# A change to a kernel

A Trainium2 kernel in raw Bass. Each change is traced through the code before it is run; then its result is given, and at the end why.

## The inputs

From the reference program:

~~~python
D_MODEL = 2048
BATCH = 1
SEQ = 256
DEPTH = 1
DEC_BATCH = 8
DEC_SEQ = 4
PAST_LEN = 256
PAGE_SIZE = 128
GDN_HEADS = 8
GDN_DK = 128
GDN_DV = 128
GDN_CONV = 4
GDN_CHUNK = 64
GDN_QK_W = GDN_HEADS * GDN_DK
GDN_V_W = GDN_HEADS * GDN_DV
DSA_HEADS = 8
DSA_KV_HEADS = 2
DSA_HEAD_DIM = 128
IDX_HEADS = 8
IDX_DIM = 64
IDX_SCALE = IDX_HEADS ** -0.5 * IDX_DIM ** -0.5
DSA_TOPK = 256
Q_BLOCK = 128
ROPE_THETA = 500000.0
ROPE_FRACTION = 4
D_FF = 5632
FFN_CONV = 3
NORM_EPS = 1e-6
kernel_name = "hybrid_gdn_dsa_convffn_decode_step"
~~~

The reference program's inputs, by name, type and shape:

~~~text
x_prompt: float32 [1, 256, 2048]
x_sample: float32 [8, 4, 2048]
c_prompt: float32 [1, 2048]
c_sample: float32 [8, 2048]
cache_k: float32 [1, 20, 128, 2, 128]
cache_v: float32 [1, 20, 128, 2, 128]
cache_idx_k: float32 [1, 20, 128, 64]
page_table: int32 [8, 2]
state_gdn: float32 [1, 8, 8, 128, 128]
state_gdn_conv: float32 [1, 8, 3, 3072]
state_ffn_conv: float32 [1, 8, 2, 11264]
w_ada: float32 [1, 2048, 12288]
b_ada: float32 [1, 12288]
g_norm1: float32 [1, 2048]
w_in: float32 [1, 2048, 10328]
w_gdn_conv: float32 [1, 4, 3072]
a_log: float32 [1, 8]
dt_bias: float32 [1, 8]
g_gdn_norm: float32 [1, 128]
w_gdn_out: float32 [1, 1024, 2048]
w_dsa_out: float32 [1, 1024, 2048]
w_o: float32 [1, 2048, 2048]
g_norm2: float32 [1, 2048]
w_up: float32 [1, 2048, 11264]
w_ffn_conv: float32 [1, 3, 11264]
b_ffn_conv: float32 [1, 11264]
w_down: float32 [1, 5632, 2048]
g_final: float32 [2048]
~~~

## The kernel

This version passes the check below. Parts that the changes do not touch are left out, as marked.

~~~python
from contextlib import ExitStack
import numpy as np
import concourse.bass as bass
from concourse import mybir
P = 128
D_MODEL, SEQ, DB, TS = 2048, 256, 8, 4
PAGE, PAST, NPOOL = 128, 256, 20
H, DK, CONV = 8, 128, 4
QH, KV, HD = 8, 2, 128
IH, ID = 8, 64
D_FF, FCONV = 5632, 3
ROPE_THETA, EPS = 500000.0, 1e-6
NS = DB * TS
N = SEQ + NS
NC = 1 + DB
NCP = NC + NC % 2
# ... lines 17 to 21 left out
QKV_T, Z_T, DSA_T = 3 * H, H, 16
# ... lines 23 to 26 left out
LV = 7
L_S = PAST + TS
TOPK_P, TOPK_S = min(256, SEQ // 4), min(256, L_S // 4)
IDX_SCALE = IH ** -0.5 * ID ** -0.5
NEG_MASK, NEG_TAKEN, BIG = -2.0e38, -3.0e38, 1.0e30
# ... lines 32 to 42 left out
PHASES = [("ada1", 2 * KT // CT * (KT // KS)), ("small", KT // KS), ("dsa", DSA_T // CT * (KT // KS)), ("z", Z_T // CT * (KT // KS)),
# ... lines 44 to 58 left out
UNITS = KV + QH
# ... lines 60 to 64 left out
def in_slot(j):
    n, s = divmod(j, KT // KS)
    if N_DSA <= n < N_Z:
        return BASE["dsa"] + D_ORDER[n - N_DSA] * (KT // KS) + s
# ... lines 69 to 78 left out
TB = 4
# ... lines 80 to 82 left out
TURN_COL = 4 * P - CT * TB * NCP
# ... lines 84 to 94 left out
    total, at, gaps = sum(w[k] for k in FILL), 0, [[] for _ in range(NPOS)]
# ... lines 96 to 104 left out
def mix_slot(j):
    kind, i = KIND[j]
    if kind == "A":
        return BASE["ada2"] + TB * (KT // KS) * (i // KT) + i % KT // KS
# ... lines 109 to 133 left out
def constants():
    f = np.float32
    c = {}
    c["ident"] = np.eye(P, dtype=f)
    c["ones"] = np.ones((P, P), f)
    j, i = np.meshgrid(np.arange(P), np.arange(P), indexing="ij")
    c["neg"] = np.where(i >= j, 0.0, -BIG).astype(f)
    c["lev"] = np.stack([((i >> (l + 1)) == (j >> (l + 1))) & (((i >> l) & 1) == 1) & (((j >> l) & 1) == 0)
                         for l in range(LV)], 1).astype(f)
    hj, js, hi_, is_ = j // NS, j % NS, i // NS, i % NS
    same = (hj == hi_) & (js % DB == is_ % DB)
    tj, ti = js // DB, is_ // DB
# ... lines 146 to 154 stand in the diff
    rot_m = np.zeros((P, 2, P), f)
    for n, d in enumerate((HD, ID)):
        rot = d // 4
        half = rot // 2
        inv = (f(ROPE_THETA) ** (-np.arange(half, dtype=f) * f(2.0 / rot))).astype(f)
        ang = (pos[None, :] * inv[:, None]).astype(f)
        cos, sin = np.cos(ang).astype(f), np.sin(ang).astype(f)
# ... lines 162 to 164 left out
            tab[o:o + half, 2 * n + 1] = tab[o + half:o + rot, 2 * n + 1] = sin
            for a in range(half):
                rot_m[o + half + a, n, o + a] = -1.0
                rot_m[o + a, n, o + half + a] = 1.0
    c["rope"], c["rotm"] = tab, rot_m
# ... lines 170 to 189 stand in the diff
DEAD = ("rope", "rotm", "causal", "causal_s")
def decoder_step(nc, A, O):
    f32, f32r, i32 = mybir.dt.float32, mybir.dt.float32r, mybir.dt.int32
    ALU, ACT, AX = mybir.AluOpType, mybir.ActivationFunctionType, mybir.AxisListType
    ds = bass.ds
    ctx = ExitStack()
    with ctx:
        base0 = ((nc.sbuf_base + 31) // 32) * 32
        class Place:
            def __init__(self, at):
                self.at = at
            def take(self, name, shape, dt=f32):
                size = 4 * int(np.prod(shape[1:]))
                t = nc.alloc_sbuf_tensor_at(name, shape, dt, offset=self.at)
                self.at += (size + 31) // 32 * 32
                return t
        fixed = Place(base0)
        consts_at = fixed.at
        consts = fixed.take("consts", [P, sum(CONST_SIZE.values())])
        cv, off = {}, 0
        for name, size in CONST_SIZE.items():
            if name == DEAD[0]:
                dead_at = (consts_at + 4 * off + 31) // 32 * 32
                dead_end = consts_at + 4 * (off + sum(CONST_SIZE[d] for d in DEAD))
            cv[name] = consts[:, off:off + size]
            off += size
# ... lines 216 to 222 stand in the diff
        causal_s, sel, eps_c, one_c = cv["causal_s"], cv["sel"], cv["eps"], cv["one"]
        vec = fixed.take("vec", [P, V_ALL])
        ada = fixed.take("ada", [P, 6 * KT, NC])
        c_f = fixed.take("c_f", [P, KT, NCP])
        ptab = fixed.take("ptab", [1, DB * (PAST // PAGE)], i32)
# ... lines 228 to 262 left out
        dsa = pl.take("dsa", [P, DSA_T, N])
        small_at = pl.at
        ikk = pl.take("ikk", [P, N])
        sm_iw = pl.take("sm_iw", [H, N])
# ... lines 267 to 269 left out
        ip = Place(in_at)
        ccx = ip.take("ccx", [P, QKV_T, NS])
        ctmp = ip.take("ctmp", [P, QKV_T, DB])
        wk_s = Place(ip.at).take("wk_s", [P, L_S])
        wsel = Place(ip.at + 4 * 272).take("wsel", [P, 2, P])
        ctl = ip.take("ctl", [P, QKV_T, HI_S])
        cpt = ip.take("cpt", [P, QKV_T, CONV - 1])
        ik_c = Place(ip.at).take("ik_c", [P, DB // 2, L_S])
        cy = ip.take("cy", [P, 2, CT, N])
        rt = ip.take("rt", [P, CT, N])
        bias_p = ip.take("bias_p", [P, P + SEQ])
        bias_s = ip.take("bias_s", [P, L_S])
        s_p = ip.take("s_p", [P, P + SEQ])
        s_s = ip.take("s_s", [P, L_S])
        p_t = ip.take("p_t", [P, 3, P])
        stat = ip.take("stat", [P, 4, 3])
        vtok = ip.take("vtok", [P, 2, KV * HD])
        vtok_s = ip.take("vtok_s", [P, KV * HD])
        pn = ip.take("pn", [P, NS])
        pn_t = ip.take("pn_t", [P, P])
        o_n = ip.take("o_n", [P, 2, P])
# ... lines 291 to 307 stand in the diff
        sm_b = zp.take("sm_b", [H, N])
        sm_t = zp.take("sm_t", [H, 2, N])
        rel = zp.take("rel", [P, 4, SEQ])
# ... lines 311 to 317 stand in the diff
        hs = Place(ht_at).take("hs", [P, KT, NS])
        np_.at += 4 * HB * N
        hf = np_.take("hf", [P, HB, SEQ])
        amul = np_.take("amul", [P, KT, NC])
        gp = Place(ring_at + 2 * 4 * KS * CT * P)
# ... lines 323 to 331 left out
        sqs = sq_.take("sqs", [P, 2 * H, NS])
# ... lines 333 to 335 left out
        rows_q = Place(gq.at).take("rows_q", [H, 4, H, NS])
# ... lines 337 to 387 left out
        hcx = fh.take("hcx", [P, 2 * FT, NS])
        htmp = Place(ht_at).take("htmp", [P, 2 * FT, DB])
        for q_ in (pl, gq, tp, fh):
            assert q_.at <= nc.sbuf_usable_end, (q_.at, nc.sbuf_usable_end)
        bank = [ctx.enter_context(nc.psum_tensor(f"bank{i}", [P, 512], f32)) for i in range(8)]
# ... lines 393 to 415 left out
        G = {n: sem("gdn_" + n) for n in (
            "pe rq tr sq ssq ln rowm e dec kend nv t bt xs us s1c r1 o rs on ot og oh ol spout").split()}
        Q = {n: sem("quad_" + n) for n in "pe kqv e dec nv t bt xs ksc r us o rs on up og oh ol".split()}
        sin, sout = [sem("quad_sin0"), sem("quad_sin1")], [sem("quad_sout0"), sem("quad_sout1")]
        g_steps = ["bc", "kt", "vt"] + [f"{n}{l}" for l in range(LV) for n in ("x", "dt")] + ["u0", "s1", "ks", "u1", "s2"]
# ... lines 421 to 424 left out
        X = {n: sem("dsa_" + n) for n in (
            "load raw rot rotd v l8 iwt iwd sw idx rel acc iqm sidx srel ssc newk ikl kvl vt vtd clr qm "
# ... lines 427 to 490 left out
        def _(sp):
# ... lines 492 to 498 left out
            def load_four(r, use, at, k):
                sp.wait_ge(raw_free[r], use + 1)
                sp.dma_start(raw_m[r], A["stream"][ds(at, TB, step=KT // KS), :, k * CT * P:(k + 1) * CT * P].rearrange("s p n -> p s n")).then_inc(raw_in[r], 16)
# ... lines 502 to 509 left out
            def gather_kv(k):
# ... lines 511 to 513 left out
                sp.dma_start(v_c[:, b, g, :],
                              A["cv"][ds(pid, 1), :, :].rearrange("s p n -> (s p) n")).then_inc(X["kvl"], 16)
# ... lines 516 to 597 left out
        def _(act):
# ... lines 599 to 773 left out
            for n in range(1, N_IN + 1):
# ... lines 775 to 779 left out
                elif n - 1 < N_QKV or n == N_IN:
                    if n - 1 == N_Z:
                        act.wait_ge(X["acc"], 2 * IH)
# ... lines 783 to 789 left out
                if n == 2:
                    act.wait_ge(X["iwt"], 1)
                    A_(iw_t[:, :, :].rearrange("p c n -> p (c n)"), bank[6][:, 0:2 * IH], ACT.Copy, scale=IDX_SCALE)
                    A_(iwc[:, :], bank[6][:, 2 * IH:2 * IH + 2], ACT.Copy, scale=IDX_SCALE).then_inc(X["iwd"], 1)
                if n == 3:
                    rows_b()
                if n == 4:
                    act.wait_ge(X["rotd"], 3)
                    for s_ in range(2):
                        act.dma_start(iq_sw[ID * s_:ID * (s_ + 1), :, :],
                                      dsa[ID * (1 - s_):ID * (2 - s_), 12:12 + IH // 2, SEQ:]).then_inc(X["sw"], 16)
                    act.dma_start(O["ik"], ikk[0:ID, :]).then_inc(out_done, 16)
                if n == 5:
# ... lines 803 to 805 left out
                    A_(vtok_s[0:NS, :], bank[5][0:NS, 0:KV * HD], ACT.Copy).then_inc(X["vtd"], 1)
                    act.wait_ge(X["rotd"], 4)
                    act.dma_start(O["k"], dsa[:, QH:QH + KV, :].rearrange("p k n -> p (k n)")).then_inc(out_done, 16)
                    act.dma_start(O["v"], dsa[:, QH + KV:QH + 2 * KV, :].rearrange("p k n -> p (k n)")).then_inc(out_done, 16)
# ... lines 810 to 823 left out
                if n == 7:
                    for s_ in range(2):
                        act.wait_ge(X["sidx"], s_ + 1)
                        A_(rel_s[:, s_, :], bank[6 + s_][:, 0:L_S], ACT.Relu).then_inc(X["srel"], 1)
# ... lines 828 to 858 left out
            def pair_act(u, k):
# ... lines 860 to 862 left out
                if k in range(2, 2 + 2 * LV, 2):
                    l = (k - 2) // 2
                    act.wait_ge(G["pe"], g_pe(u, f"x{l}"))
                    if l == 0:
                        act.wait_ge(G["bt"], LV * u + 2)
# ... lines 868 to 1041 left out
        def _(dve):
            V = nc.vector
            T_, S_, STT, CP = V.tensor_tensor, V.tensor_scalar, V.scalar_tensor_tensor, V.tensor_copy
            row = lambda a: a.rearrange("p k n -> p (k n)")
            def cond_copy(n):
# ... lines 1047 to 1049 left out
                CP(cond_2[n % 2][:, :], bank[2 * (n % 2)][:, 0:CT * P]).then_inc(cond_cp, 1)
# ... lines 1051 to 1066 left out
            def scale_x(q):
                xq = x[:, 4 * q:4 * q + 4, :]
                T_(xq, xq, bank[7][:, 0:N].unsqueeze(1).to_broadcast([P, 4, N]), ALU.mult).then_inc(xr_ready, 1)
# ... lines 1070 to 1117 left out
            of_b16 = lambda a: a.unsqueeze(2).to_broadcast([P, KT, TS, DB])
            def second_scale():
                STT(amul[:, :, :], ada[:, 4 * KT:5 * KT, :], 1.0, vec[:, V_G2:V_G2 + KT].unsqueeze(2).to_broadcast([P, KT, NC]), ALU.add, ALU.mult)
                dve.drain()
            def second_samples(ks, count):
                T_(hs_p[:, ks, :], hs[:, ks, :], bank[7][:, SEQ:N].unsqueeze(1).to_broadcast([P, count, NS]), ALU.mult)
                dve.drain()
                sh = ada[:, 3 * KT + ks.start:3 * KT + ks.stop, 1:NC].unsqueeze(2).to_broadcast([P, count, TS, DB])
# ... lines 1126 to 1133 left out
            def second_norm():
                ka, kb = slice(0, 4), slice(4, KT)
# ... lines 1136 to 1152 left out
            bc4 = lambda a, s: a.to_broadcast(s)
            def cos_part(n):
# ... lines 1155 to 1160 left out
                if n == 0:
                    CP(sm_a[:, :], bank[1][0:H, 0:N])
                    CP(sm_b[:, :], bank[1][32:32 + H, 0:N])
                    CP(sm_iw[:, :], bank[1][64:64 + H, 0:N])
# ... lines 1165 to 1177 left out
            def rows_part():
                dve.wait_ge(row_act, 1)
                STT(sm_t[:, 1, :], sm_t[:, 0, :], 0.0, sm_a[:, :], ALU.max, ALU.add)
                S_(sm_b[:, :], sm_b[:, :], 1.0, None, ALU.add)
                dve.drain()
                V.memset(sm_t[:, 0, :], 1.0)
                S_(sm_t[:, 1, :], sm_t[:, 1, :], heads_v[:, 0:1], -1.0, ALU.mult, ALU.mult)
                V.reciprocal(rows[:, 1, :], sm_b[:, :])
                dve.drain()
                for c in range(2):
                    V.tensor_tensor_scan(rows[:, 0, c * P:(c + 1) * P], sm_t[:, 0, 0:P], sm_t[:, 1, c * P:(c + 1) * P], 0.0,
                                         ALU.mult, ALU.add)
                CP(rows[:, 0, SEQ:SEQ + DB], sm_t[:, 1, SEQ:SEQ + DB])
                for t in range(1, TS):
# ... lines 1192 to 1195 left out
                for c in range(2):
                    S_(rows[:, 3, c * P:(c + 1) * P], rows[:, 0, c * P:(c + 1) * P], rows[:, 0, (c + 1) * P - 1:(c + 1) * P], None, ALU.subtract)
                T_(rows[:, 3, SEQ:].rearrange("p (t b) -> p t b", b=DB), rows[:, 0, SEQ:].rearrange("p (t b) -> p t b", b=DB),
                   rows[:, 0, N - DB:N].unsqueeze(1).to_broadcast([H, TS, DB]), ALU.subtract).then_inc(row_dve, 1)
            def accumulate(m):
                dve.wait_ge(X["rel"], m + 1)
                c, h_ = divmod(m, IH)
                out_ = sc_p[:, 0:P] if c == 0 else sc_p[:, P:]
                in_, w_ = rel[:, m % 4, 0:P if c == 0 else SEQ], iw_t[:, c, h_:h_ + 1]
                if h_ == 0:
                    S_(out_, in_, w_, None, ALU.mult)
                else:
                    STT(out_, in_, w_, out_, ALU.mult, ALU.add)
                dve.drain()
# ... lines 1210 to 1223 stand in the diff
                for s_, w_, t8 in which:
                    V.max(out=t8, in_=w_ if r else s_)
                dve.drain()
                for s_, w_, t8 in which:
                    V.match_replace(out=w_, in_to_replace=t8, in_values=w_ if r else s_, imm_value=NEG_TAKEN)
# ... lines 1229 to 1235 left out
            def prompt_bias():
                T_(wk_p[:, :], wk_p[:, :], sc_p[:, :], ALU.not_equal)
                dve.drain()
                S_(sc_p[:, 0:P], causal[:, 0, 0:P], 0.0, None, ALU.is_gt)
                S_(sc_p[:, P:], causal[:, 1, :], 0.0, None, ALU.is_gt)
                dve.drain()
                T_(wk_p[:, :], wk_p[:, :], sc_p[:, :], ALU.mult)
                dve.drain()
                S_(bias_p[:, :], wk_p[:, :], BIG, -BIG, ALU.mult, ALU.add)
                dve.drain()
            def sample_bias():
                s_, w_, t8 = sets[2]
                V.max(out=t8, in_=w_)
                dve.drain()
                V.memset(t8[:, TOPK_S - TOPK_P:], -NEG_TAKEN)
                dve.drain()
                V.match_replace(out=w_, in_to_replace=t8, in_values=w_, imm_value=NEG_TAKEN)
# ... lines 1253 to 1255 left out
                S_(s_, causal_s, 0.0, None, ALU.is_gt)
                dve.drain()
                T_(w_, w_, s_, ALU.mult)
                dve.drain()
                S_(bias_s[:, :], w_, BIG, -BIG, ALU.mult, ALU.add)
# ... lines 1261 to 1268 stand in the diff
                dve.wait_ge(X["s"], u + 1)
                if u < KV:
                    T_(s_s[:, :], bank[4][:, 0:L_S], bias_s[:, :], ALU.add)
                    dve.drain()
                    V.tensor_reduce(stat[:, 2, 2:3], s_s[:, :], AX.X, ALU.max)
                    dve.drain()
                    S_(stat[:, 0, 2:3], stat[:, 2, 2:3], -(HD ** -0.5), None, ALU.mult)
# ... lines 1276 to 1278 left out
                    T_(pn[:, :].rearrange("p (t b) -> p t b", b=DB), s_s[:, PAST:].unsqueeze(2).to_broadcast([P, TS, DB]),
                       cv["pnm"].rearrange("p (t b) -> p t b", b=DB), ALU.mult)
# ... lines 1281 to 1285 left out
                V.tensor_reduce(stat[:, 2, 0:1], s_p[:, 0:P], AX.X, ALU.max)
                V.tensor_reduce(stat[:, 2, 1:2], s_p[:, P:], AX.X, ALU.max)
                dve.drain()
                S_(stat[:, 0, 0:2], stat[:, 2, 0:2], -(HD ** -0.5), None, ALU.mult)
                dve.drain()
# ... lines 1291 to 1300 stand in the diff
            def out_part(u):
                dve.wait_ge(X["o"], u + 1)
                if u < KV:
                    V.reciprocal(stat[:, 3, 2:3], stat[:, 1, 2:3])
                    dve.drain()
                    S_(o_n[:, 0, :], bank[6][:, 0:P], stat[:, 3, 2:3], None, ALU.mult)
                else:
                    V.reciprocal(stat[:, 3, 0:2], stat[:, 1, 0:2])
                    dve.drain()
                    for c in range(2):
                        S_(o_n[:, c, :], bank[6][:, c * P:(c + 1) * P], stat[:, 3, c:c + 1], None, ALU.mult)
                dve.drain()
                dve.sem_inc(X["on"], 1)
            def keep_part(u):
                dve.wait_ge(X["ot"], u + 1)
                if u < KV:
                    ps = bank[7][:, 0:P].rearrange("p (h n) -> p h n", h=hg_)
                    hi_ = do_r[:, hg_ * u:hg_ * (u + 1), SEQ:]
                    CP(hi_, ps)
# ... lines 1320 to 1322 left out
                else:
                    h = u - KV
                    CP(do_r[:, h, 0:SEQ], bank[7][:, 0:SEQ])
# ... lines 1326 to 1329 left out
            def history():
                dve.wait_ge(const_in, 80)
                h0, h1, h2 = (ccx[:, :, m * DB:(m + 1) * DB] for m in range(CONV - 1))
                wq = lambda w_: vec[:, V_WC + w_ * QKV_T:V_WC + (w_ + 1) * QKV_T].unsqueeze(2).to_broadcast([P, QKV_T, DB])
# ... lines 1334 to 1367 left out
            def sample_rows():
                dve.wait_ge(row_act, 2)
                for m in range(4):
                    T_(rows_q[:, m, :, :], rows[:, m, SEQ:].unsqueeze(1).to_broadcast([H, H, NS]),
                       sel[0:H, :].unsqueeze(2).to_broadcast([H, H, NS]), ALU.mult)
                for c in range(2):
                    S_(em[:, c, :], sel[0:H, :], rows[:, 2, c * P + P - 1:c * P + P], None, ALU.mult)
                dve.drain()
                dve.sem_inc(G["rq"], 1)
            def head_rows(u):
                for hh in range(2):
                    last = S_(rows_m[:, hh, :], rows[:, 0, 0:SEQ], sel[0:H, 2 * u + hh:2 * u + hh + 1], None, ALU.mult)
                last.then_inc(G["rowm"], 1)
            def first_tables():
                dve.wait_ge(G["tr"], 1)
                CP(tb[:, 0:4, :].rearrange("p m n -> p (m n)"), bank[6][:, 0:4 * NT])
                CP(eend[:, :], bank[6][:, P:P + H * DB + 2 * H])
                CP(rows[:, 3, 0:SEQ], rows_q[:, 0, :, :].rearrange("p h n -> p (h n)"))
                dve.drain()
                head_rows(0)
                S_(tb[:, T_NE, :], tb[:, T_E, :], -1.0, None, ALU.mult)
                for s in range(2):
                    S_(fb[:, s, :], cv["bcol"], t_q(T_F, s), None, ALU.mult)
                dve.drain()
            def last_tables():
                dve.wait_ge(G["ln"], 1)
                T_(tb[:, T_D, :], ik_t[:, :], tb[:, T_B, :], ALU.mult)
                S_(tb[:, T_C, :], tb[:, T_C, :], DK ** -0.5, None, ALU.mult)
                dve.drain()
            def mix_clear():
                V.memset(bank[2][:, 0:CT * P], 0.0).then_inc(cond_cp, 1)
# ... lines 1399 to 1410 stand in the diff
            dve.sem_inc(conv_z, 1)
            sin_part(0)
            cos_part(1)
            rows_part()
            sin_part(1)
# ... lines 1416 to 1422 stand in the diff
            accumulate(0)
            accumulate(1)
            sin_part(3)
            for m in range(2, IH):
                accumulate(m)
            for m in range(KV):
                CP(kt_c[:, :, m, PAST:L_S], dsa[:, QH + m, SEQ:].rearrange("p (t b) -> p b t", b=DB))
            dve.drain()
            dve.sem_inc(X["newk"], 1)
            accumulate(IH)
            accumulate(IH + 1)
            dve.wait_ge(X["sw"], 32)
            for u in range(2):
                pr = slice(ID * u, ID * (u + 1))
                CP(ik_c[pr, :, PAST:L_S], ikk[pr, SEQ:].rearrange("p (t q u) -> p q u t", q=DB // 2, u=2)[:, :, u, :])
                iqm_half(u)
                accumulate(IH + 2 + 2 * u)
                accumulate(IH + 3 + 2 * u)
            dve.drain()
            dve.sem_inc(X["iqm"], 1)
            accumulate(2 * IH - 2)
            accumulate(2 * IH - 1)
# ... lines 1445 to 1457 left out
            T_(sc_s[:, :], bank[6][:, 0:L_S], causal_s, ALU.min)
# ... lines 1459 to 1493 left out
            def mix_copy(g):
# ... lines 1495 to 1497 left out
                CP(cond_t[:, :], bank[2][:, 0:CT * P]).then_inc(cond_cp, 1)
            def mix_bias(g):
                t = 2 * KT + CT * TB * g
                qc = lambda a: a.rearrange("p (q c) n -> p q c n", c=CT)
                dve.wait_ge(cond_done, 2 * KT // CT + g + 1)
                T_(qc(ada[:, t:t + CT * TB, :]),
                   bank[7][:, TURN_COL:TURN_COL + CT * TB * NCP].rearrange("p (c q n) -> p q c n", c=CT, q=TB)[:, :, :, 0:NC],
                   qc(vec[:, V_BADA + t:V_BADA + t + CT * TB].unsqueeze(2).to_broadcast([P, CT * TB, NC])), ALU.add).then_inc(ada_free, 1)
# ... lines 1506 to 1514 left out
            def pair_scale(u):
                dve.wait_ge(G["rs"], u + 1)
                for ch in range(4):
                    S_(o_t[:, ch, :], o_t[:, ch, :], rsq[:, ch:ch + 1], t_p(T_C, u, ch), ALU.mult, ALU.mult)
# ... lines 1519 to 1531 left out
            def level_mask(l):
                T_(bt[:, l % 2, :, :], ch4(bank[6][:, :]), lev[:, l, :].unsqueeze(1).to_broadcast([P, 4, P]), ALU.mult).then_inc(G["bt"], 1)
            def pair_dve(u, k):
                if k == 0:
                    dve.wait_ge(G["pe"], g_pe(u, "bc"))
                    for ch in range(4):
                        last = STT(dec[:, ch, :], bank[3][:, ch * P:(ch + 1) * P], t_p(T_GC, u, ch), cv["neg"], ALU.subtract, ALU.min)
                    last.then_inc(G["e"], 1)
                    dve.wait_ge(G["pe"], g_pe(u, "kt"))
                    for ch in range(4):
                        last = S_(kend[:, ch, :], bank[4][:, ch * P:(ch + 1) * P], t_p(T_F, u, ch), None, ALU.mult)
# ... lines 1543 to 1572 left out
                if k == 17:
                    dve.wait_ge(G["pe"], g_pe(u, "s1"))
                    CP(st_p[:, :, :].rearrange("p h n -> p (h n)"), bank[3][:, 0:2 * P]).then_inc(G["s1c"], 1)
# ... lines 1576 to 1602 left out
            def quad_dve(s, k):
                col = lambda m: bank[7][:, m * P:(m + 1) * P]
                if k == 0:
                    dve.wait_ge(Q["pe"], q_pe(s, "kt"))
                    STT(e_s[:, :], col(0), t_q(T_GC, s), cv["neg_s"], ALU.subtract, ALU.min).then_inc(Q["e"], 1)
# ... lines 1608 to 1615 left out
                    T_(bt_s[:, :, :], col(1).unsqueeze(1).to_broadcast([P, 2, P]), lev_s, ALU.mult).then_inc(Q["bt"], 1)
                if k == 1:
                    dve.wait_ge(Q["pe"], q_pe(s, "vt"))
                    S_(nv_s[:, :], col(0), t_q(T_N, s), None, ALU.mult).then_inc(Q["nv"], 1)
# ... lines 1620 to 1626 left out
                if k == 9:
                    dve.wait_ge(Q["pe"], q_pe(s, "kss", 3))
                    CP(ks_c[:, :, :].rearrange("p m n -> p (m n)"), bank[7][:, 0:2 * P]).then_inc(Q["ksc"], 1)
# ... lines 1630 to 1636 left out
                if k == 14:
                    dve.wait_ge(Q["rs"], s + 1)
                    S_(o_s[:, :], o_s[:, :], rsq_s[:, :], t_q(T_C, s), ALU.mult, ALU.mult).then_inc(Q["on"], 1)
# ... lines 1640 to 1784 left out
        def _(pe):
            MM = nc.tensor.matmul
            row = lambda a: a.rearrange("p k n -> p (k n)")
            def tr(out, in_, n):
                return nc.tensor.transpose(out, in_, ident[0:n, 0:n])
# ... lines 1790 to 1792 left out
            def cond(n, s_):
# ... lines 1794 to 1797 left out
                for k in range(KS):
                    last = MM(bank[2 * (n % 2)][32 * k:32 * k + NCP, 0:CT * P], c_f[:, s_ * KS + k, :], raw[r][:, k, :],
                              start=(s_ == 0), stop=(s_ == KT // KS - 1))
                last.then_inc(raw_free[r], 1)
            def cond_four(j, g, k):
# ... lines 1803 to 1806 left out
                for q in range(TB):
                    last = MM(bank[2][32 * q:32 * q + NCP, 0:CT * P], c_f[:, k, :], raw_m[r][:, q, :], start=(k == 0), stop=(k == KT - 1))
                last.then_inc(raw_free[r], 1)
            def turn(n):
# ... lines 1811 to 1814 left out
                for c in range(CT):
                    last = MM(bank[2 * bs + 1][:, (2 * c + q) * NCP:(2 * c + q + 1) * NCP], cond_2[n % 2][:, c * P:(c + 1) * P],
                              cv["fold1"], start=True, stop=True)
# ... lines 1818 to 1853 left out
            def norm_part(n, s_):
                pe.wait_ge(sq_ready, 4 + (n - 1) * KT + s_ + 1)
                MM(bank[7][:, 0:N], ones, sq[:, s_ % 2, :], start=(s_ == 0), stop=(s_ == KT - 1)).then_inc(sq_used, 1)
# ... lines 1857 to 1859 left out
            def first_sum(q):
                pe.wait_ge(sq_sum, q + 1)
                last = MM(bank[7][:, 0:N], ones, sq1[:, 4 * q, :], start=(q == 0), stop=(q == 3))
# ... lines 1863 to 1881 left out
                    ins = MM(bank[4 + c][:, 0:N], rotm[:, kind, :], rt[:, c, :], start=True, stop=True)
                ins.then_inc(X["rot"], 1)
            def weights_t():
                pe.wait_ge(X["l8"], 1)
# ... lines 1886 to 1892 stand in the diff
                pe.wait_ge(X["v"], 1)
                pe.wait_ge(X["rotd"], 4)
                for c in range(2):
                    for m in range(KV):
                        tr(bank[4][:, (c * KV + m) * P:(c * KV + m + 1) * P], dsa[:, QH + KV + m, c * P:(c + 1) * P], P)
                for m in range(KV):
                    ins = tr(bank[5][0:NS, m * P:(m + 1) * P], dsa[:, QH + KV + m, SEQ:], P)
                ins.then_inc(X["vt"], 1)
            def index_unit(m):
# ... lines 1902 to 1906 left out
                c, h_ = divmod(m, IH)
                pr = slice(ID * (h_ % 2), ID * (h_ % 2) + ID)
                w_ = P if c == 0 else SEQ
                MM(bank[6 + m % 2][:, 0:w_], dsa[pr, 12 + h_ // 2, c * P:(c + 1) * P], ikk[pr, 0:w_],
                   start=True, stop=True).then_inc(X["idx"], 1)
            def index_samples():
                pe.wait_ge(X["rel"], 2 * IH)
# ... lines 1914 to 1922 stand in the diff
                for hg in range(2):
                    ins = MM(bank[6][:, 0:L_S], wsel[:, hg, :], rel_s[:, hg, :], start=(hg == 0), stop=(hg == 1))
                ins.then_inc(X["ssc"], 1)
            def unit_scores(u):
                if u < KV:
                    pe.wait_ge(X["qm"], u + 1)
# ... lines 1929 to 1937 stand in the diff
                    MM(bank[4][:, 0:P], dsa[:, h, 0:P], kt_h[:, 0:P], start=True, stop=True)
                    ins = MM(bank[4][:, P:P + SEQ], dsa[:, h, P:SEQ], kt_h[:, 0:SEQ], start=True, stop=True)
                ins.then_inc(X["s"], 1)
            def unit_turn(u):
                pe.wait_ge(X["p"], u + 1)
                if u < KV:
                    pe.wait_ge(X["pn"], u + 1)
                    for g in range(2):
                        tr(bank[5][:, g * P:(g + 1) * P], s_s[:, g * P:(g + 1) * P], P)
                    ins = tr(bank[5][0:NS, 2 * P:3 * P], pn[:, :], P)
                else:
                    for c in range(3):
                        ins = tr(bank[5][:, c * P:(c + 1) * P], s_p[:, c * P:(c + 1) * P], P)
                ins.then_inc(X["pt"], 1)
            def unit_values(u):
# ... lines 1953 to 1962 stand in the diff
                    vt = lambda c: vtok[:, c, kv * HD:(kv + 1) * HD]
                    pe.wait_ge(X["pts"], h + 1)
                    MM(bank[6][:, 0:P], p_t[:, 0, :], vt(0), start=True, stop=True)
                    MM(bank[6][:, P:2 * P], p_t[:, 1, :], vt(0), start=True, stop=False)
                    ins = MM(bank[6][:, P:2 * P], p_t[:, 2, :], vt(1), start=False, stop=True)
                ins.then_inc(X["o"], 1)
            def unit_back(u):
# ... lines 1970 to 1977 stand in the diff
                pe.wait_ge(G["rq"], 1)
                pe.wait_ge(X["end"], UNITS)
                for m in range(4):
                    for c in range(2):
                        tr(bank[6][:, m * NT + c * H:m * NT + (c + 1) * H], rows[:, m, c * P:(c + 1) * P], H)
                    for s in range(2):
                        MM(bank[6][:, m * NT + 2 * H + s:m * NT + 2 * H + s + 1],
                           rows_q[:, m, 4 * s:4 * s + 4, :].rearrange("p h n -> p (h n)"), ones[0:H, 0:1], start=True, stop=True)
                MM(bank[6][:, P:P + H * DB].rearrange("p (h b) -> p h b", h=H), ones[0:H, :], rows_q[:, T_E, :, NS - DB:], start=True, stop=True)
                MM(bank[6][:, P + H * DB:P + H * DB + 2 * H], ones[0:H, :], em[:, :, :].rearrange("p c h -> p (c h)"),
                   start=True, stop=True).then_inc(G["tr"], 1)
            def token_sums(part):
# ... lines 1990 to 1994 left out
                for h in range(H):
                    MM(bank[7][:, m * NT + c * H + h:m * NT + c * H + h + 1], sqp[:, t + h, c * P:(c + 1) * P], ones[:, 0:1],
                       start=True, stop=True)
                ins = MM(bank[7][:, m * NT + 2 * H + c:m * NT + 2 * H + c + 1],
                         sqs[:, t + 4 * c:t + 4 * c + 4, :].rearrange("p h n -> p (h n)"), ones[:, 0:1], start=True, stop=True)
# ... lines 2000 to 2052 left out
            def fill_turn(g, done):
# ... lines 2054 to 2057 left out
                for c in range(CT):
                    last = MM(bank[7][:, TURN_COL + c * TB * NCP:TURN_COL + (c + 1) * TB * NCP], cond_t[:, c * P:(c + 1) * P],
                              cv["folds"], start=True, stop=True)
# ... lines 2061 to 2083 left out
            def pair_back(u):
                pe.wait_ge(G["on"], u + 1)
                for ch in range(4):
                    ins = tr(blk(5, ch), o_t[:, ch, :], P)
                ins.then_inc(G["ot"], 1)
            def pair_pe(u, k):
# ... lines 2090 to 2111 left out
                if k in range(2, 2 + 2 * LV, 2):
                    l = (k - 2) // 2
                    pe.wait_ge(G["t"], (LV + 1) * u + l + 1)
                    pe.wait_ge(G["bt"], LV * u + l + 1)
# ... lines 2116 to 2118 left out
                if k in range(3, 3 + 2 * LV, 2):
                    l = (k - 3) // 2
                    pe.wait_ge(G["xs"], LV * u + l + 1)
                    if l == 0:
                        pe.wait_ge(G["bt"], LV * u + 2)
# ... lines 2124 to 2131 left out
                if k == 16:
                    pe.wait_ge(G["t"], (LV + 1) * (u + 1))
# ... lines 2134 to 2164 left out
            def quad_pe(s, k):
                v2 = lambda a, b: a.rearrange("p m (t b) -> p m t b", b=DB)[:, :, :, b]
                if k == 0:
# ... lines 2168 to 2175 left out
                    tr(blk(7, 3), kqv[:, 0, :], P).then_inc(Q["pe"], 1)
                if k == 1:
                    pe.wait_ge(Q["bt"], s + 1)
                    tr(blk(7, 0), kqv[:, 2, :], P).then_inc(Q["pe"], 1)
# ... lines 2180 to 2200 left out
                if k == 10:
                    pe.wait_ge(Q["ksc"], s + 1)
                    tr(blk(7, 2), ks_c[:, 0, :], P)
                    tr(blk(7, 3), ks_c[:, 1, :], P).then_inc(Q["pe"], 1)
# ... lines 2205 to 2210 left out
                if 13 <= k < 21:
# ... lines 2212 to 2216 left out
                    pr = slice(NS * (m // 2), NS * (m // 2 + 1))
# ... lines 2218 to 2220 left out
                if k == 21:
                    pe.wait_ge(Q["up"], 8 * s + 8)
                    pe.wait_ge(Q["on"], s + 1)
                    tr(blk(7, 0), o_s[:, :], P).then_inc(Q["pe"], 1)
# ... lines 2225 to 2286 left out
def kernel(**inputs):
# ... lines 2288 to 2358 left out
    ip, isa = split(tokens(o["ik"], 1))
# ... lines 2360 to 2369 left out
~~~

## The check

Each version is built for the chip and then run in the instruction-level simulator with its race detector on. The run must end, and the outputs must be finite and agree with the reference within bounds. A version can fail by a data race, a semaphore race, a deadlock, NaN or inf, wrong values, a read of memory that it has not written, or a refusal by the build. The simulator fills memory that was never written with NaN and refuses most reads of bytes that still belong to an earlier tile.

## Change 1, to the kernel above

~~~diff
--- before.py
+++ after.py
@@ -146,9 +146,9 @@
     c["neg_s"] = np.where(same & (ti >= tj), 0.0, -BIG).astype(f)
     c["lev_s"] = np.stack([same & ((ti >> 1) == (tj >> 1)) & ((ti & 1) == 1) & ((tj & 1) == 0),
                            same & ((ti >> 1) == 1) & ((tj >> 1) == 0)], 1).astype(f)
-    c["pnm"] = (np.arange(P)[:, None] % DB == np.arange(NS)[None, :] % DB).astype(f)
-    mb = (np.arange(NS)[None, :] % DB == np.arange(DB)[:, None]).astype(f)
-    c["maskb"] = np.broadcast_to(mb[None], (P, DB, NS)).copy()
+    row_c, row_t, row_b = np.arange(P) // NS, np.arange(P) % DB // 2, np.arange(P) % 2
+    row_n = row_t * DB + 2 * row_c + row_b
+    c["pnm"] = (row_n[:, None] % DB == np.arange(NS)[None, :] % DB).astype(f)
     c["bcol"] = (np.arange(P)[:, None] % DB == np.arange(DB)[None, :]).astype(f)
     pos = np.concatenate([np.arange(SEQ), PAST + np.repeat(np.arange(TS), DB)]).astype(f)
     tab = np.zeros((P, 4, N), f)
@@ -170,20 +170,19 @@
     q = np.arange(P)[:, None, None] + P * np.arange(2)[None, :, None]
     c["causal"] = np.where(np.arange(SEQ)[None, None, :] <= q, -NEG_TAKEN, NEG_MASK).astype(f)
     cs = np.full((P, L_S), -NEG_TAKEN, f)
-    t = np.arange(P) % NS // DB
-    cs[:, PAST:] = np.where(np.arange(TS)[None, :] <= t[:, None], -NEG_TAKEN, NEG_MASK)
+    cs[:, PAST:] = np.where(np.arange(TS)[None, :] <= row_t[:, None], -NEG_TAKEN, NEG_MASK)
     c["causal_s"] = cs
     sel = np.zeros((P, H), f)
     sel[:H] = np.eye(H)
     c["sel"] = sel
-    c["tsel"] = (np.arange(P)[:, None] % NS == np.arange(NS)[None, :]).astype(f)
+    c["tsel"] = (row_n[:, None] == np.stack([row_n[NS * q:NS * q + DB] for q in range(DB // 2)]).reshape(-1)[None, :]).astype(f)
     c["folds"], c["fold1"] = np.zeros((P, TB, NCP), f), np.zeros((P, NCP), f)
     for g in range(TB):
         c["folds"][32 * g:32 * g + NCP, g] = c["fold1"][32 * g:32 * g + NCP] = np.eye(NCP)
     c["eps"] = np.full((P, 1), EPS, f)
     c["one"] = np.ones((P, 1), f)
     return c
-CONST_SIZE = {"ident": P, "ones": P, "folds": TB * NCP, "fold1": NCP, "eps": 1, "one": 1, "neg": P, "lev": LV * P, "neg_s": P, "lev_s": 2 * P, "pnm": NS, "maskb": DB * NS,
+CONST_SIZE = {"ident": P, "ones": P, "folds": TB * NCP, "fold1": NCP, "eps": 1, "one": 1, "neg": P, "lev": LV * P, "neg_s": P, "lev_s": 2 * P, "pnm": NS,
               "bcol": DB, "rope": 4 * N, "rotm": 2 * P, "causal": 2 * SEQ, "causal_s": L_S,
               "sel": H, "tsel": NS}
 CONST_1 = 2 * P + (TB + 1) * NCP + 2
@@ -216,7 +215,6 @@
         ident, ones = cv["ident"], cv["ones"]
         lev = cv["lev"].rearrange("p (l i) -> p l i", l=LV)
         lev_s = cv["lev_s"].rearrange("p (l i) -> p l i", l=2)
-        maskb = cv["maskb"].rearrange("p (b i) -> p b i", b=DB)
         rope = cv["rope"].rearrange("p (m n) -> p m n", m=4)
         rotm = cv["rotm"].rearrange("p (m n) -> p m n", m=2)
         causal = cv["causal"].rearrange("p (c k) -> p c k", c=2)
@@ -291,17 +289,17 @@
         iw_t = ip.take("iw_t", [P, 2, IH])
         iwc = ip.take("iwc", [P, 2])
         top8 = ip.take("top8", [P, 3, 8])
-        lhs8 = Place(ip.at).take("lhs8", [IH, IH, NS])
-        iq_sw = Place(ip.at + 4 * IH * NS).take("iq_sw", [P, IH // 2, NS])
-        rel_s = Place(ip.at + 4 * (IH + IH // 2) * NS).take("rel_s", [P, 2, L_S])
-        q_m = ip.take("q_m", [P, DB, QH // KV, NS])
+        lhs8 = Place(ip.at).take("lhs8", [IH, 2, P])
         sc_s = ip.take("sc_s", [P, L_S])
+        iq_sw = ip.take("iq_sw", [P, IH // 2, NS])
+        rel_s = ip.take("rel_s", [P, 2, L_S])
+        q_m = ip.take("q_m", [P, 2, P])
         assert ip.at <= qkv_at, (ip.at, qkv_at)
         jp = Place(qkv_at)
         kt_c = jp.take("kt_c", [P, DB, KV, L_S])
-        p_tm = jp.take("p_tm", [P, 2, DB, P])
+        wk_p = Place(jp.at).take("wk_p", [P, P + SEQ])
+        p_tm = jp.take("p_tm", [P, 2, 2, P])
         sc_p = jp.take("sc_p", [P, P + SEQ])
-        wk_p = Place(jp.at - 4 * (P + SEQ) - 4 * 2 * DB * P).take("wk_p", [P, P + SEQ])
         assert jp.at <= z_at
         zp = Place(z_at)
         sm_a = zp.take("sm_a", [H, N])
@@ -311,7 +309,7 @@
         assert zp.at <= dsa_at
         tp = Place(tail_at)
         v_c = tp.take("v_c", [P, DB, PAST // PAGE, KV * HD])
-        iqm = tp.take("iqm", [P, 2, DB // 2, IH // 2, NS])
+        iqm = tp.take("iqm", [P, 2, P])
         np_ = Place(rows_at)
         sq = np_.take("sq", [P, 2, N])
         ht_at = np_.at
@@ -1210,14 +1208,12 @@
                 dve.sem_inc(X["acc"], 1)
             def iqm_half(u):
                 pr = slice(ID * u, ID * (u + 1))
-                mb = maskb[pr, :, :].rearrange("p (q u) n -> p q u n", u=2)[:, :, u, :]
                 for same in (1, 0):
                     v_ = u if same else 1 - u
                     src = dsa[pr, 12:12 + IH // 2, SEQ:] if same else iq_sw[pr, :, :]
-                    for hg in range(2):
-                        out_ = iqm[pr, hg, :, :, :].rearrange("p q (k v) n -> p q k v n", v=2)[:, :, :, v_, :]
-                        T_(out_, src[:, 2 * hg:2 * hg + 2, :].unsqueeze(1).to_broadcast([ID, DB // 2, 2, NS]),
-                           mb.unsqueeze(2).to_broadcast([ID, DB // 2, 2, NS]), ALU.mult)
+                    for g in range(2):
+                        CP(iqm[pr, g, :].rearrange("p (c k v t b) -> p c k v t b", c=DB // 2, k=2, v=2, b=2)[:, :, :, v_, :, u],
+                           src[:, 2 * g:2 * g + 2, :].rearrange("p k (t c b) -> p c k t b", c=DB // 2, b=2)[:, :, :, :, u])
             sets = [(sc_p[:, 0:P], wk_p[:, 0:P], top8[:, 0, :]), (sc_p[:, P:], wk_p[:, P:], top8[:, 1, :]),
                     (sc_s[:, :], wk_s[:, :], top8[:, 2, :])]
             def take_eight(r, which):
@@ -1261,8 +1257,9 @@
                 dve.drain()
             hg_ = QH // KV
             def mask_q(kv):
-                T_(q_m[:, :, :, :], dsa[:, hg_ * kv:hg_ * (kv + 1), SEQ:].unsqueeze(1).to_broadcast([P, DB, hg_, NS]),
-                   maskb.unsqueeze(2).to_broadcast([P, DB, hg_, NS]), ALU.mult)
+                for b in range(2):
+                    CP(q_m[:, b, :].rearrange("p (c h t b) -> p c h t b", c=DB // 2, h=hg_, b=2)[:, :, :, :, b],
+                       dsa[:, hg_ * kv:hg_ * (kv + 1), SEQ:].rearrange("p h (t c b) -> p c h t b", c=DB // 2, b=2)[:, :, :, :, b])
                 dve.drain()
                 dve.sem_inc(X["qm"], 1)
             def scores_part(u):
@@ -1291,10 +1288,9 @@
                 dve.sem_inc(X["m"], 1)
             def mask_p(u):
                 dve.wait_ge(X["pt"], u + 1)
-                for g in range(2):
-                    T_(p_tm[:, g, :, :].rearrange("p b (h n) -> p b h n", h=hg_),
-                       bank[5][:, g * P:(g + 1) * P].rearrange("p (h n) -> p h n", h=hg_).unsqueeze(1).to_broadcast([P, DB, hg_, NS]),
-                       maskb.unsqueeze(2).to_broadcast([P, DB, hg_, NS]), ALU.mult)
+                for b in range(2):
+                    CP(p_tm[:, :, b, :].rearrange("p g (j b) -> p g j b", b=2)[:, :, :, b],
+                       bank[5][:, 0:2 * P].rearrange("p (g j b) -> p g j b", g=2, b=2)[:, :, :, b])
                 CP(pn_t[0:NS, :], bank[5][0:NS, 2 * P:3 * P])
                 dve.drain()
                 dve.sem_inc(X["ptm"], 1)
@@ -1399,12 +1395,18 @@
             dve.wait_ge(const_in, 64)
             cos_part(0)
             dve.sem_inc(small_done, 1)
-            T_(lhs8[:, :, :], sm_iw[:, SEQ:].unsqueeze(1).to_broadcast([IH, IH, NS]),
-               sel[0:IH, :].unsqueeze(2).to_broadcast([IH, IH, NS]), ALU.mult)
+            for g in range(2):
+                for c in range(DB // 2):
+                    T_(lhs8[:, g, :].rearrange("p (c h t b) -> p c h t b", c=DB // 2, h=hg_, b=2)[:, c, :, :, :],
+                       sm_iw[:, SEQ:].rearrange("p (t c b) -> p c t b", c=DB // 2, b=2)[:, c, :, :].unsqueeze(1).to_broadcast([IH, hg_, TS, 2]),
+                       sel[0:IH, 4 * g:4 * g + 4].unsqueeze(2).unsqueeze(3).to_broadcast([IH, hg_, TS, 2]), ALU.mult)
             dve.drain()
             dve.sem_inc(X["l8"], 1)
             V.memset(vtok_s[:, :], 0.0)
             V.memset(pn_t[:, :], 0.0)
+            V.memset(q_m[:, :, :], 0.0)
+            V.memset(p_tm[:, :, :, :], 0.0)
+            V.memset(iqm[:, :, :], 0.0)
             V.memset(ccx[:, :, HI_S:], 0.0)
             dve.drain()
             dve.sem_inc(X["clr"], 1)
@@ -1416,7 +1418,8 @@
             cos_part(2)
             dve.wait_ge(X["iwd"], 1)
             for hg in range(2):
-                S_(wsel[:, hg, :].rearrange("p (h n) -> p h n", h=hg_), cv["tsel"].unsqueeze(1).to_broadcast([P, hg_, NS]),
+                S_(wsel[:, hg, :].rearrange("p (c h n) -> p c h n", h=hg_, n=DB),
+                   cv["tsel"].rearrange("p (c n) -> p c n", n=DB).unsqueeze(2).to_broadcast([P, P // NS, hg_, DB]),
                    iwc[:, hg:hg + 1], None, ALU.mult)
             sin_part(2)
             cos_part(3)
@@ -1886,7 +1889,7 @@
                 for c in range(2):
                     tr(bank[6][:, c * IH:(c + 1) * IH], sm_iw[:, c * P:(c + 1) * P], IH)
                 for hg in range(2):
-                    ins = MM(bank[6][:, 2 * IH + hg:2 * IH + hg + 1], lhs8[:, 4 * hg:4 * hg + 4, :].rearrange("p h n -> p (h n)"),
+                    ins = MM(bank[6][:, 2 * IH + hg:2 * IH + hg + 1], lhs8[:, hg, :],
                              ones[0:IH, 0:1], start=True, stop=True)
                 ins.then_inc(X["iwt"], 1)
             def values_t():
@@ -1914,9 +1917,8 @@
                 pe.wait_ge(X["iqm"], 1)
                 pe.wait_ge(X["ikl"], 16 * DB * (PAST // PAGE))
                 for hg in range(2):
-                    for q in range(DB // 2):
-                        ins = MM(bank[6 + hg][:, 0:L_S], iqm[:, hg, q, :, :].rearrange("p h n -> p (h n)"), ik_c[:, q, :],
-                                 start=(q == 0), stop=(q == DB // 2 - 1))
+                    for c in range(DB // 2):
+                        ins = MM(bank[6 + hg][NS * c:NS * (c + 1), 0:L_S], iqm[:, hg, NS * c:NS * (c + 1)], ik_c[:, c, :], start=True, stop=True)
                     ins.then_inc(X["sidx"], 1)
             def sample_scores():
                 pe.wait_ge(X["srel"], 2)
@@ -1929,9 +1931,10 @@
                     if u == 0:
                         pe.wait_ge(X["newk"], 1)
                         pe.wait_ge(X["kvl"], 16 * 2 * DB * (PAST // PAGE))
-                    for b in range(DB):
-                        ins = MM(bank[4][:, 0:L_S], q_m[:, b, :, :].rearrange("p h n -> p (h n)"), kt_c[:, b, u, :],
-                                 start=(b == 0), stop=(b == DB - 1))
+                    for b in range(2):
+                        for c in range(DB // 2):
+                            ins = MM(bank[4][NS * c:NS * (c + 1), 0:L_S], q_m[:, b, NS * c:NS * (c + 1)], kt_c[:, 2 * c + b, u, :],
+                                     start=(b == 0), stop=(b == 1))
                 else:
                     h = u - KV
                     kt_h = dsa[:, QH + h // (QH // KV), :]
@@ -1953,10 +1956,14 @@
                 if u < KV:
                     pe.wait_ge(X["ptm"], u + 1)
                     pe.wait_ge(X["vtd"], 1)
+                    rows_c = lambda c: slice(NS * c, NS * (c + 1))
                     for g in range(2):
-                        for b in range(DB):
-                            MM(bank[6][:, 0:P], p_tm[:, g, b, :], v_c[:, b, g, u * HD:(u + 1) * HD], start=(g == 0 and b == 0), stop=False)
-                    ins = MM(bank[6][:, 0:P], pn_t[:, :], vtok_s[:, u * HD:(u + 1) * HD], start=False, stop=True)
+                        for b in range(2):
+                            for c in range(DB // 2):
+                                MM(bank[6][rows_c(c), 0:P], p_tm[:, g, b, rows_c(c)], v_c[:, 2 * c + b, g, u * HD:(u + 1) * HD],
+                                   start=(g == 0 and b == 0), stop=False)
+                    for c in range(DB // 2):
+                        ins = MM(bank[6][rows_c(c), 0:P], pn_t[:, rows_c(c)], vtok_s[:, u * HD:(u + 1) * HD], start=False, stop=True)
                 else:
                     h = u - KV
                     kv = h // (QH // KV)
@@ -1970,8 +1977,13 @@
                 pe.wait_ge(X["on"], u + 1)
                 if u:
                     pe.wait_ge(X["end"], u)
-                for c in range(1 if u < KV else 2):
-                    ins = tr(bank[7][:, c * P:(c + 1) * P], o_n[:, c, :], P)
+                if u < KV:
+                    for h in range(QH // KV):
+                        ins = MM(bank[7][:, NS * h:NS * (h + 1)], o_n[:, 0, :],
+                                 ident.rearrange("p (c h t b) -> p h t c b", h=QH // KV, t=TS, b=2)[:, h, :, :, :], start=True, stop=True)
+                else:
+                    for c in range(2):
+                        ins = tr(bank[7][:, c * P:(c + 1) * P], o_n[:, c, :], P)
                 ins.then_inc(X["ot"], 1)
             def token_rows():
                 pe.wait_ge(row_act, 2)
~~~

### Trace

1. Hunks in order.
- Constants: `pnm`, `causal_s` and `tsel` are re-indexed by row (c h t b); `maskb` is deleted.
- `CONST_SIZE` and `cv`: `maskb` is removed.
- Placement: `lhs8`, `sc_s`, `iq_sw`, `rel_s` and `q_m` are relaid; `p_tm` shrinks to [P,2,2,P]; `wk_p` is `Place(jp.at)`; `iqm` becomes [P,2,P].
- DVE: `iqm_half`, `mask_q` and `mask_p` become strided copies.
- DVE prologue: `lhs8` is built in 8 operations, three memsets are added before `X["clr"]`, and `wsel` is re-indexed.
- PE: `weights_t` reads `lhs8[:, hg, :]`; `index_samples`, `unit_scores` and `unit_values` write 32-row blocks of banks 6, 7 and 4; `unit_back` uses a permuted identity.

2. Row map. `row_n = row_t * DB + 2 * row_c + row_b`, with p = 32c + 8h + 2t + b. Row 0 is token 0. Row 45 = 32+8+4+1 has c=1, h=1, t=2, b=1, so n = 16+2+1 = 19. Row 127 has n = 24+6+1 = 31. `pnm` compares n mod 8, the sample 2c+b. `causal_s` uses t. Both agree with the map.

3. `tsel` columns: `row_n[32q:32q+8]` for q=0..3 gives 32 columns in order (c, t b). `wsel` views them as [P,4,8], broadcast to [P,4,4,8], and its output (c h n) has the same shape. Each output row sums the four rows with its token, one per index head, for each hg. This is the required sum.

4. `lhs8`: for g, c the output is [8,4,4,2], `sm_iw` gives [8,4,4,2] and `sel` selects head 4g+h. The matmul against `ones[0:IH, 0:1]` gives one weight per row, matching the head order k, v of `iqm`. `lhs8` now shares its start with `sc_s`. Could `sc_s` overwrite it early? `sc_s` is written from bank 6 by `T_(sc_s[:, :], bank[6][:, 0:L_S], causal_s, ALU.min)`, far below `dve.wait_ge(X["iwd"], 1)`, and `iwd` follows `iwt`, the PE read of `lhs8`. Closed.

5. Space of the `ip` part: `sc_s` 1056 (rounded) + `iq_sw` 512 + `rel_s` 2080 + `q_m` 1024 = 4672 bytes. Before: `q_m` 4096 + `sc_s` 1056 = 5152. It shrinks. `rel_s` and `iq_sw` no longer overlap `q_m`, so an early clear of `q_m` survives `iq_sw` and `rel_s`.

6. `iqm_half`: output dims after indexing v and b are (p, c, k, t), and the source is the same. For u=0, b=0 slots on partitions 0-63 are written; for u=1, b=1 slots on 64-127. `same` chooses v=u from `dsa`, otherwise v=1-u from the swapped copy. The untouched slots need zero, supplied by `V.memset(iqm[:, :, :], 0.0)`. `ik_c` holds sample 2c+u on half u. The product for row (h,t,b) meets only its own sample.

7. Index matmuls: out `bank[6 + hg][32c:32c+32, 0:260]`, lhsT K=128, M=32, rhs [128,260]. The start partitions are 0/32/64/96, and 260 fp32 fit a bank. The Trainium skill's PSUM page says `first_mm` clears one bank over the quadrants written, so start=True for c=1 leaves quadrant 0 alone. `unit_scores` with b=0 starting and b=1 stopping per quadrant is sound too, as is `unit_values`, where (g=0, b=0) starts each c and `pn_t` finishes.

8. `mask_q`: b=0 and b=1 write alternate columns of their own slab; the other columns rely on the memset. Both units write the same slots, so the zeros persist to u=1.

9. `unit_back`: rhs `ident` (c h t b -> h t c b) gives columns n = 8t+2c+b in bank 7 at 32h, which `keep_part` reads as (h n). Values are right. The output is flat 32 while rhs is 4x4x2; whether the builder insists on equal ranks is not shown, and the element counts agree.

10. `p_tm` zeros. `mask_p` writes only
`CP(p_tm[:, :, b, :].rearrange("p g (j b) -> p g j b", b=2)[:, :, :, b], ...)`.
For b=0 the even columns of slab 0 are written, for b=1 the odd columns of slab 1. `unit_values` reads whole 32-column blocks `p_tm[:, g, b, rows_c(c)]`. Hence odd columns in slab 0 must be zero: row 1 belongs to sample 1, yet slab 0 multiplies `v_c[:, 2*c+0, ...]`. The only printed clear is the prologue's `V.memset(p_tm[:, :, :, :], 0.0)`.

11. Does anything write those bytes between? `wk_p = Place(jp.at).take("wk_p", [P, P + SEQ])` is taken without advancing `jp`, and the next line takes `p_tm` at the same `jp.at`. `wk_p` is 384 floats and `p_tm` 512. Thus `wk_p[0:128]` is slab (g=0,b=0), 128..255 is (0,1), and 256..383 is (1,0). Only (1,1) is free.

12. When is `wk_p` written? `take_eight` does `V.match_replace(out=w_, ...)` on it, and `prompt_bias` leaves it as a 0/1 mask through `T_(wk_p, wk_p, sc_p, ALU.mult)`. `wk_p` needs `sc_p`, complete only after `accumulate(2 * IH - 1)`, so these writes come after the clear. The old alias was at the same start, and was safe because the old `mask_p` overwrote every element. The old address: jp.at - 1536 - 8192 is exactly the start of the old `p_tm`. The new `mask_p` overwrites half.

13. Could `mask_p(0)` and `(1)` precede the `wk_p` writes? The call lines 1459 to 1493 are left out. The prompt scores finish before `sc_s` is even read from bank 6, and `take_eight(r, which)` serves prompt and sample sets by rounds, so prompt selection before the units is strongly indicated. If so, stale 1.0 entries stand in the slots needed as zero and whole V rows of another sample are added in bank 6. The values are finite. DVE orders these with drains, and the bytes are written, so neither a race nor NaN arises from it.

14. Moved first writes: the `iqm`, `q_m` and `p_tm` memsets touch `tail_at`, `in_at` and `qkv_at` regions earlier than before. Their prior occupants and waits are left out. `accumulate(0)` writes `sc_p` in the `qkv_at` region soon after the memsets, and `vtok_s` was already cleared nearby in the `in_at` region. For `tail_at` no line settles it; a race there is possible but not shown.

15. Weighing: the row maps, quadrant matmuls and the other zero fills hold. The fault found is the `wk_p`/`p_tm` overlap, whose zeros are lost before partial copies. It occurs on every schedule once the prompt selection precedes the sample units. The early memsets are a lesser, unseen race risk. The forecast is finite wrong sample attention outputs.

Verdict before the run: it gives wrong values (chance of passing: 7 in 100).

### Result

The version read memory that it had not written, or went out of bounds.

~~~text
RuntimeError: Attempt to read data for sbuf tensor p_tm_113 (id: 70) accessed memory that's potentially conflicting with
  - wk_p_112 (line 202, 
~~~

## Trying a fix

Steps 10 to 12 found this overlap. The message, cut after "line 202,", names the read tile `p_tm_113` and its conflicting tile `wk_p_112`. The repair must give `wk_p` bytes apart from `p_tm`; placing it after `sc_p` leaves every early-written tile where it is.

~~~diff
--- before.py
+++ after.py
@@ -298,7 +298,7 @@
         jp = Place(qkv_at)
         kt_c = jp.take("kt_c", [P, DB, KV, L_S])
-        wk_p = Place(jp.at).take("wk_p", [P, P + SEQ])
         p_tm = jp.take("p_tm", [P, 2, 2, P])
         sc_p = jp.take("sc_p", [P, P + SEQ])
+        wk_p = jp.take("wk_p", [P, P + SEQ])
         assert jp.at <= z_at
         zp = Place(z_at)
~~~

The selection no longer touches the cleared slots, so the partial copies keep their zeros. After `kt_c` the three tiles take 2048 + 1536 + 1536 = 5120 bytes, against 9728 before the change, so `assert jp.at <= z_at` holds. `wk_p` lands inside the bytes of the old `p_tm`. What remains is a fault after the first `p_tm` read, in `unit_back` or an early memset; the row maps make that unlikely. Chance of passing: 86 in 100.

The patched version passed the check.

The run confirms that separate bytes for `wk_p` remove the refused read, and it shows no later fault. The patch cures the fault: the cleared slots of `p_tm` keep their zeros until `unit_values` reads them. It keeps the whole change and gives up only the shared address, 1536 more bytes within `assert jp.at <= z_at`. Separate bytes are one repair, not the only one as "must" suggests: a clear of `p_tm` after the last use of `wk_p` and before `mask_p` would also restore the zeros. The run does not prove each early memset alone, and the patched version was not run on a chip.

## Why change 1 failed

The check refuses most reads of bytes that still belong to an earlier tile. For the reads that it refuses, a tile may share bytes with one used before it only if every byte read was last written through the tile that is read. Before the change the two tiles also began at one address, but the old `mask_p` wrote every element. By the code's arithmetic, a chip would add other samples' V rows, scaled by stale mask values.

The trace in hindsight. Steps 10 to 12 hold. Step 13 stopped short at its end: "The values are finite. DVE orders these with drains, and the bytes are written, so neither a race nor NaN arises from it." That is true of races and NaN, but it leaves out the third way to fail: bytes written through `wk_p` may not be read through `p_tm`, and the read is refused before any output is compared. The forecast of step 15 and the verdict therefore named the wrong kind of failure. The two `take` calls at one address and the partial `CP(p_tm[:, :, b, :]...` showed the overlap before the run. That `wk_p` is written before the first read of `p_tm` rests on calls in the left-out lines 1459 to 1493, and the message bears it out.

The race that step 14 held possible did not show: the patched version keeps the early memsets, with `p_tm` at the same address, and passes with the race detector on.

To carry over. When a tile that was rewritten whole becomes one cleared once and then partly rewritten, check every tile sharing its bytes for a write between the clear and the read; in this simulator most reads of such a leftover are refused as another tile's data before wrong values can show.
